# A change to a kernel

A Trainium2 kernel in raw Bass. Each change is traced through the code before it is run; then its result is given, and at the end why.

## The inputs

From the reference program:

~~~python
D_MODEL = 1024
BATCH = 1
SEQ = 512
DEPTH = 2
DEC_BATCH = 8
DEC_SEQ = 4
PAST_LEN = 2048
PAGE_SIZE = 128
MIX_WIDTH = D_MODEL
HEAD_DIM = 64
GLA_HEADS = 4
GLA_DV = (MIX_WIDTH // 2) // GLA_HEADS
GLA_DK = GLA_DV // 2
GLA_QK_W = GLA_HEADS * GLA_DK
GLA_V_W = GLA_HEADS * GLA_DV
GATE_RANK = 16
GATE_NORM = 16.0
GLA_CHUNK = 64
SWA_HEADS = (MIX_WIDTH - GLA_V_W) // HEAD_DIM
SWA_KV_HEADS = 2
SWA_GROUP = SWA_HEADS // SWA_KV_HEADS
SWA_Q_W = SWA_HEADS * HEAD_DIM
SWA_KV_W = SWA_KV_HEADS * HEAD_DIM
WINDOW = 128
ROT_DIM = HEAD_DIM // 4
ROPE_THETA = 500000.0
D_FF = 2816
EPS = 1e-6
IN_SPLITS = (GLA_QK_W, GLA_QK_W, GLA_V_W, GLA_V_W, GATE_RANK, SWA_Q_W, SWA_KV_W, SWA_KV_W)
IN_WIDTH = 2 * GLA_QK_W + 2 * GLA_V_W + GATE_RANK + SWA_Q_W + 2 * SWA_KV_W
kernel_name = 'hymba_gla_swa_macaron_step'
_drawn_inputs = setup_inputs
def setup_inputs(seed: int = 0) -> dict:
    key = jax.random.key(seed)
    ks = jax.random.split(key, 24)
    f32 = jnp.float32
    win_buf = min(WINDOW, PAST_LEN)
    def nrm(k, shape, scale):
        return jax.random.normal(k, shape, f32) * scale
    def gain(k, shape):
        return 1.0 + 0.02 * jax.random.normal(k, shape, f32)
    return {
        'x_prompt': nrm(ks[0], (BATCH, SEQ, D_MODEL), 1.0),
        'x_sample': nrm(ks[1], (DEC_BATCH, DEC_SEQ, D_MODEL), 1.0),
        'state_gla': nrm(ks[2], (DEPTH, DEC_BATCH, GLA_HEADS, GLA_DK, GLA_DV), 0.5),
        'cache_swa_k': nrm(ks[3], (DEPTH, DEC_BATCH, win_buf, SWA_KV_HEADS, HEAD_DIM), 1.0),
        'cache_swa_v': nrm(ks[4], (DEPTH, DEC_BATCH, win_buf, SWA_KV_HEADS, HEAD_DIM), 1.0),
        'norm_ffn1': gain(ks[5], (DEPTH, D_MODEL)),
        'w_ffn1_gu': nrm(ks[6], (DEPTH, D_MODEL, 2 * D_FF), D_MODEL ** -0.5),
        'w_ffn1_down': nrm(ks[7], (DEPTH, D_FF, D_MODEL), D_FF ** -0.5),
        'norm_mix': gain(ks[8], (DEPTH, D_MODEL)),
        'w_in': nrm(ks[9], (DEPTH, D_MODEL, IN_WIDTH), D_MODEL ** -0.5),
        'w_gate_up': nrm(ks[10], (DEPTH, GATE_RANK, GLA_QK_W), GATE_RANK ** -0.5),
        'b_gate': nrm(ks[11], (DEPTH, GLA_QK_W), 0.1),
        'gla_norm': gain(ks[12], (DEPTH, GLA_V_W)),
        'attn_sinks': nrm(ks[13], (DEPTH, SWA_HEADS), 0.5),
        'swa_norm': gain(ks[14], (DEPTH, SWA_Q_W)),
        'w_out': nrm(ks[15], (DEPTH, MIX_WIDTH, D_MODEL), MIX_WIDTH ** -0.5),
        'norm_ffn2': gain(ks[16], (DEPTH, D_MODEL)),
        'w_ffn2_gu': nrm(ks[17], (DEPTH, D_MODEL, 2 * D_FF), D_MODEL ** -0.5),
        'w_ffn2_down': nrm(ks[18], (DEPTH, D_FF, D_MODEL), D_FF ** -0.5),
        'norm_final': gain(ks[19], (D_MODEL,)),
    }
def setup_inputs(seed=0):
    import zlib
    import numpy as np
    out = dict(_drawn_inputs(seed))
    spreads = {}
    factors = {'norm_ffn1': 3.562,
     'gla_norm': 20.95,
     'attn_sinks': 4.601,
     'swa_norm': 12.931,
     'norm_ffn2': 6.334,
     'norm_final': 7.98}
    for name, (base, spread) in spreads.items():
        noise = np.random.default_rng([zlib.crc32(name.encode()), seed]).standard_normal(out[name].shape)
        drawn = base * np.exp(spread * noise) if base else spread * noise
        out[name] = __import__('jax').numpy.asarray(drawn.astype(out[name].dtype))
    for name, factor in factors.items():
        out[name] = (out[name] * factor).astype(out[name].dtype)
    return out
~~~

## The kernel

This version passes the check below. Parts that the changes do not touch are left out, as marked.

~~~python
from contextlib import ExitStack
import numpy as np
import concourse.bass as bass
from concourse import mybir
F32 = mybir.dt.float32
F32R = mybir.dt.float32r
I32 = mybir.dt.int32
ALU = mybir.AluOpType
ACT = mybir.ActivationFunctionType
AX_X = mybir.AxisListType.X
P = 128
D = 1024
DEPTH = 2
SEQ = 512
NB = 8
NT = 4
SAMP = NB * NT
T = SEQ + SAMP
TH = T // 2
KT = D // P
# ... lines 21 to 28 left out
NBLK = SEQ // WIN
GH = 4
DN_CH = -(-FT // KT)
CH_GU = 2 * FT
CH_FFN = CH_GU + KT * DN_CH
RING = 4
# ... lines 35 to 38 left out
CH_MIX = CH_IN + KT
CH_LAYER = 2 * CH_FFN + CH_MIX
# ... lines 41 to 43 left out
PHASE = FT // 2
N1 = PHASE - PLAIN
ND = KT // 2
GU2 = N1 + ND
NU = GU2 + PHASE + ND
# ... lines 49 to 51 left out
WB = KH * P
PB = PLAIN * P
PL_GU = 2 * PLAIN
# ... lines 55 to 58 left out
OPS = ["A11", "S1", "S2", "A12", "S4", "S3", "A22"]
SUMS = ["S1", "S3", "S2", "S4"]
POOL_LOW = ["A11", "A12", "S4", "S3", "A22"]
RHS = ["B11", "B21", "B22", "T2", "T3", "T4", "T1"]
PRODUCTS = {"A11": ("B11", 0, True), "S1": ("T1", 2, True), "S2": ("T2", 1, True), "A12": ("B21", 0, False),
            "S4": ("B22", 2, False), "S3": ("T3", 1, False), "A22": ("T4", 0, True)}
SETS = [PRODUCTS[op][0] for op in OPS]
B_ORDER = ["n11", "n12", "n13", "n14", "T1", "n21", "n22", "n23", "n24", "T2", "T3", "T4"]
SLAB = {"B11": 0, "B12": 1, "T1": 2, "B21": 3, "B22": 4, "T3": 5, "T2": 0, "T4": 1}
GU_PAIR = [2, 0, 1, 0, 1, 2]
HIGH_ORDER = ["B11", "T1", "B21", "B22", "T2", "T3", "T4"]
# ... lines 70 to 75 stand in the diff
def in_chunk(name):
    return IN_TILES.index(name)
def ring_slot(l, p):
# ... lines 79 to 146 left out
def trunk(nc, xT, stream, gains, lparams, wa1, wa2, cos_t, sin_t, swa_mask, samp_mask, gla_mask,
# ... lines 148 to 158 left out
    with ctx:
# ... lines 160 to 182 left out
        for l in range(DEPTH):
            last = (2 * ring_slot(l, PL_GU) + len(OPS)) % (2 * RING) * WB * 4
            s_tmp.append([sb(f"s_tmp{l}{i}", [P, WB], at=plan["at"] - (2 - i) * RING * KT * P * 4 + last)
                          for i in range(2)])
        pl_raw = sb("pl_raw", [P, PB], at=plan["at"])
        rs = sb("rs", [P, T])
# ... lines 189 to 192 left out
        ssum = sb("ssum", [P, T])
        ones = sb("ones", [P, P])
        ident = sb("ident", [P, P])
        lp = sb("lp", [P, 52])
        st = sb("st", [P, 2, 24])
        nsk = sb("nsk", [P, 10])
        eps = sb("eps", [P, 1])
# ... lines 200 to 203 left out
        ost = sb("ost", [P, NBLK * GH])
        assert plan["at"] <= nc.sbuf_usable_end, plan["at"]
        LG, BG, GG, SG, SK, SKS, LG1 = 0, 24, 26, 30, 34, 42, 44
# ... lines 207 to 260 left out
        ps = ctx.enter_context(nc.psum_tensor("ps", [P, 8, 512], F32))
        def pair(i):
            return ps[:, 2 * i:2 * i + 2, 0:TH]
        def halves(ap):
            return ap.rearrange("p (h n) -> p h n", h=2)
# ... lines 266 to 279 left out
        def bank(s, i):
            return ps[:, s % 2 * 3 + i, 0:TH]
# ... lines 282 to 285 left out
        def scratch(half, s):
            if s >= GU2 + PHASE:
                return [d_tmp[half][:, i, :] for i in range(4)]
            return [a_buf[:, 1, 0:TH], a_buf[:, 1, TH:T], ssum[:, 0:TH], ssum[:, TH:T]]
# ... lines 290 to 293 left out
        def down_before(l, half, s):
            return (2 * l + half) * 2 * ND + min(max(s - N1, 0), ND) + max(s - GU2 - PHASE, 0)
# ... lines 296 to 325 left out
        def sem(name):
            return ctx.enter_context(nc.semaphore(name))
# ... lines 328 to 350 left out
        pl_low = sem("pl_low")
        pl_done = sem("pl_done")
        copied = sem("copied")
        staged = sem("staged")
        rs_spread = sem("rs_spread")
# ... lines 356 to 359 left out
        u3_made = sem("u3_made")
        right_made = sem("right_made")
        unit_out = sem("unit_out")
        x_out = sem("x_out")
# ... lines 364 to 372 left out
        norm_summed = sem("norm_summed")
        norm_root = sem("norm_root")
# ... lines 375 to 377 left out
        part_sq = sem("part_sq")
# ... lines 379 to 382 left out
        rs_ready = sem("rs_ready")
        lp_loaded = sem("lp_loaded")
        x_loaded = [sem(f"x_loaded{n}") for n in range(KT)]
        start_loaded = sem("start_loaded")
# ... lines 387 to 392 stand in the diff
        states_stored = sem("states_stored")
        kv_stored = sem("kv_stored")
# ... lines 395 to 404 left out
        first, last = m[m_names[0]].num, m[m_names[-1]].num
# ... lines 406 to 415 left out
        def out_count(l, half, n):
            return (down_before(l, half, GU2 + PHASE) + n // 2) * 4 + (4 if n % 2 else 2)
        def pair_loads(l, half, s):
            return ((2 * l + half) * (NU // 2 + 1 - s % 2) + s // 2 + 1) * 16
        def first_down(s):
# ... lines 421 to 426 stand in the diff
            if stage == 0:
                return h_ready, k + 1
# ... lines 429 to 431 left out
            return part_low, part_count(l, p // 2, k, 1)
        block = ctx.enter_context(nc.Block())
        @block.sync
        def _(sp):
            def whole(l, p, c):
                n = l * PL_LAYER + p
                if n >= RAW:
                    sp.wait_ge(lo_ready, n + 1 - RAW)
                sp.dma_start(w_raw[:, p % RAW, :], stream[l * CH_LAYER + c]).then_inc(raw_loaded[p % RAW], 16)
            def block(l, half, s, name):
                part = 0 if name in ("A11", "A21") else WB
                src = l * CH_LAYER + half * (CH_FFN + CH_MIX) + (name[1] == "2")
                src += CH_GU + 3 * down_before(0, 0, s) if is_down(s) else 2 * tile_of(s)
                done = blk_loaded[name + "ab"[s % 2] if name == "A22" else name]
                sp.dma_start(source(name, s, l), stream[src, :, part:part + WB]).then_inc(done, 16)
            def after_sum(n, name):
                sp.wait_ge(sum_made, n * 4 + SUMS.index(name) + 1)
            def after_low(n, name):
                sp.wait_ge(pool_low, n * 5 + POOL_LOW.index(name) + 1)
            def unit_blocks(l, half, s):
                n = unit(l, half, s)
                if s == 0:
                    ch = l * PL_LAYER + half * PL_H1 + PL_GU
                    sp.wait_ge(lo_ready, ch - 1)
                    block(l, half, s, "A11")
                    block(l, half, s, "A12")
                    sp.wait_ge(lo_ready, ch)
# ... lines 459 to 472 left out
            def plain_block(l, half, s, i):
                d = down_before(l, half, s)
                src = l * CH_LAYER + half * (CH_FFN + CH_MIX) + CH_GU + 3 * down_before(0, 0, s) + 2
                sp.wait_ge(pl_low, 2 * d + i)
                sp.dma_start(pl_raw[:, :], stream[src, :, i * PB:(i + 1) * PB]).then_inc(pl_loaded, 16)
            def ffn_half(l, half):
# ... lines 479 to 489 left out
                if not half or l + 1 < DEPTH:
                    src = l * CH_LAYER + (CH_LAYER if half else CH_FFN)
                    after_sum(n, "S4")
                    after_low(n, "A12")
                    sp.dma_start(w_raw[:, 0, :], stream[src]).then_inc(raw_loaded[0], 16)
                    after_sum(n, "S3")
                    after_low(n, "A22")
                    sp.dma_start(w_raw[:, 1, :], stream[src + 1]).then_inc(raw_loaded[1], 16)
                plain_block(l, half, NU - 1, 1)
            whole(0, 0, 0)
            for n in range(X_ACT, KT):
                sp.dma_start(x[:, n, :], xT[:, n, :]).then_inc(x_loaded[n], 16)
            sp.dma_start(ident[:, :], ident_d).then_inc(start_loaded, 16)
            sp.dma_start(bm[:, :], bmask).then_inc(start_loaded, 16)
            for l in range(DEPTH):
                ffn_half(l, 0)
# ... lines 506 to 515 stand in the diff
            pool.memset(ones[:, :], 1.0).then_inc(ones_set, 1)
            def low(l, p):
                pool.wait_ge(hi_ready, l * PL_LAYER + p + 1)
# ... lines 519 to 529 left out
            def plain_low(l, half, s, i):
                pool.wait_ge(pl_high, 2 * down_before(l, half, s) + i + 1)
# ... lines 532 to 537 left out
                pool.tensor_tensor(pl_lo[i][:, :], pl_raw[:, :], pl_hi[i][:, :].bitcast(F32),
                                   ALU.subtract).then_inc(pl_low, 1)
# ... lines 540 to 589 left out
            def scale_s0():
                pool.wait_ge(m["go_done"], 1)
                for i in range(2):
                    part = s0[:, 4 * i:4 * i + 4, :, :]
                    decay = ebl[:, :, 8 + 4 * i:12 + 4 * i].rearrange("p g b -> p b g").unsqueeze(3)
                    pool.tensor_tensor(part, part, decay.to_broadcast([P, 4, 2, P]),
                                       ALU.mult).then_inc(m["s0_scaled"], 1)
            for l in range(DEPTH):
# ... lines 598 to 619 left out
                if l + 1 < DEPTH:
                    low(l + 1, 0)
                plain_low(l, 1, NU - 1, 1)
                add_square(l, 2, KT - 3)
                if l + 1 < DEPTH:
                    low(l + 1, 1)
                add_square(l, 2, KT - 2)
                if l + 1 < DEPTH:
# ... lines 628 to 633 stand in the diff
                cols = slice(col, col + P)
                for w, r in ((w_hi, rhs_hi), (w_lo, rhs_hi), (w_hi, rhs_lo)):
                    for hf in range(2):
                        ins = pe.matmul(dst[:, hf, :], w[:, slot, cols], r[:, hf * TH:(hf + 1) * TH],
                                        start=first and w is w_hi and r is rhs_hi,
                                        stop=last and r is rhs_lo)
# ... lines 640 to 669 left out
            def quarter_sum(j, squares, start, stop):
                return pe.matmul(ps[j * 32:(j + 1) * 32, 6, 0:QT], ones[:, 0:32], squares[:, j * QT:(j + 1) * QT],
                                 start=start, stop=stop, skip_group_check=True)
            def quarter_spread(j):
                return pe.matmul(ps[:, 6 + j // 2, j % 2 * QT:(j % 2 + 1) * QT],
                                 ident[:, j * 32:j * 32 + 1].to_broadcast([P, P]), nrt, start=True, stop=True)
            def norm_sum(phase):
                pe.wait_ge(ssum_ready, phase + 1)
# ... lines 678 to 699 stand in the diff
                    ins = quarter_spread(j)
                ins.then_inc(rs_spread, 1)
            def unit_product(l, half, s, op, ks=range(KH)):
# ... lines 703 to 706 left out
                for k in ks:
                    for w, side in ((hi, 0), (lo, 0), (hi, 1)):
                        ins = pe.matmul(bank(s, at), w[:, k * P:(k + 1) * P], moving[:, k, side, r, :],
# ... lines 710 to 712 left out
            def plain_product(s, i, at, hf):
                for k in range(PLAIN):
                    for w, side in ((pl_hi[i], 0), (pl_lo[i], 0), (pl_hi[i], 1)):
                        ins = pe.matmul(bank(s, at), w[:, k * P:(k + 1) * P], act_p[:, k, side, hf * TH:(hf + 1) * TH],
                                        start=False, stop=k == PLAIN - 1 and side == 1, skip_group_check=True)
                ins.then_inc(pl_done, 1)
# ... lines 719 to 723 left out
            def banks_free(l, half, s, op):
# ... lines 725 to 729 left out
                elif s >= 2 and is_down(s - 2):
                    if op == "A11" and s - 2 >= GU2 + PHASE and not is_final(l, half):
                        pe.wait_ge(part_low, part_count(l, half, 2 * (s - 2 - GU2 - PHASE) + 1, 1))
                    elif op == "A11":
                        pe.wait_ge(x_out, down_before(l, half, s - 1) * 4)
# ... lines 735 to 745 left out
            def act_wait(l, half, s, op, pair_at):
# ... lines 747 to 749 left out
                else:
                    pe.wait_ge(c_ready, n * 3 + {"A11": 1, "A12": 2, "S4": 2, "S3": 3, "A22": 3}[op])
            def window(l, half, s):
                n, d = unit(l, half, s), down_before(l, half, s)
                if first_down(s):
                    pe.wait_ge(act_ready, plains(l, half, tile_of(s - 1) // PHASE * PHASE + PLAIN - 1) + 1)
                    for op in OPS[0:3]:
                        operand_ready(n, op)
                        banks_free(l, half, s, op)
                        act_wait(l, half, s, "S3", NPAIR - 2)
                        act_wait(l, half, s, "S2", NPAIR - 2)
                        unit_product(l, half, s, op, range(NPAIR - 1))
                for op in OPS:
# ... lines 763 to 773 left out
                    elif op == "A22" and s >= GU2 + PHASE and not is_final(l, half):
                        pe.wait_ge(part_low, part_count(l, half, 2 * (s - GU2 - PHASE), 0))
                    elif op == "A22" and is_down(s):
                        pe.wait_ge(x_out, 4 * d + 1)
# ... lines 778 to 786 left out
                        act_wait(l, half, s, op, NPAIR - 1)
                    unit_product(l, half, s, op).then_inc(prod_done, 1)
# ... lines 789 to 794 stand in the diff
                        pe.wait_ge(pl_low, 2 * d + 2)
                        plain_product(s, 1, 0, 0)
                        pe.wait_ge(u3_made, n + 1)
                        plain_product(s, 1, 1, 1)
# ... lines 799 to 854 left out
            def mixer(l):
                ch = l * PL_LAYER + PL_MIX
                stage = l * 3 + 1
                for pos, (step, i) in enumerate(STEPS):
# ... lines 859 to 962 left out
                    elif step == "samp_t":
                        pe.wait_ge(m["normed"], len(UNITS) + 1)
                        pe.wait_ge(m["attn_out"], len(UNITS))
                        src = s_tile(0)
# ... lines 967 to 972 left out
                    elif step == "samp_o":
# ... lines 974 to 979 left out
                        for b in range(NB):
                            ins = pe.matmul(ps[:, 7, 0:2 * P].rearrange("p (g n) -> p g n", g=2)
# ... lines 982 to 984 left out
                                            skip_group_check=True)
# ... lines 986 to 1081 left out
                    elif step == "gs_o":
# ... lines 1083 to 1086 left out
                        for h in range(GH):
                            pr, hh = divmod(h, 2)
                            pe.matmul(ps[h * SAMP:(h + 1) * SAMP, 6, 0:P], atts[0:SAMP, hh, pr, :],
                                      v_tok[0:SAMP, 4, h * P:(h + 1) * P], start=True, stop=False,
                                      skip_group_check=True)
# ... lines 1092 to 1115 left out
                    elif step == "otr" and i == NBLK:
                        pe.wait_ge(m["o_out"], NBLK)
                        pe.transpose(ps[:, 6, 0:P], oS[:, :], ident[:, :]).then_inc(m["gtr_done"], 1)
                    elif step == "otr":
# ... lines 1120 to 1126 left out
                        for h in range(GH):
                            ins = pe.transpose(gla_out(i)[0][:, h, :], oT[:, i, h % 2, h // 2, :], ident[:, :])
                        ins.then_inc(m["otr_done"], 1)
                for n in range(KT):
# ... lines 1131 to 1134 left out
                    output_half(l, 1, n, pair((n + 2) % 4))
            pe.wait_ge(ones_set, 1)
            for l in range(DEPTH):
# ... lines 1138 to 1145 stand in the diff
                act.wait_ge(raw_loaded[p % RAW], l * (PL_LAYER // RAW * 16) + (p // RAW + 1) * 16)
                if freed is None:
                    act.wait_ge(chunk_done, l * PL_LAYER + p + 1 - RING)
                else:
                    act.wait_ge(prod_done, freed)
                act.activation(w_hi[:, ring_slot(l, p), :], w_raw[:, p % RAW, :], ACT.Copy).then_inc(hi_ready, 1)
            def square(l, n):
                act.wait_ge(x_ready, x_count(l, n))
                act.activation(h_mid[:, 0, n, :], pair((n + 2) % 4), ACT.Copy,
                               scale=lp[:, LG + KT + n:LG + KT + n + 1])
                if n >= 3:
                    act.wait_ge(sq_added, (l * 3 + 1) * (KT - 2) + n - 2)
                dst = ssum[:, :] if n == 0 else sq_buf[:, n % 2, :]
# ... lines 1159 to 1165 stand in the diff
                src = x[:, n, part] if is_final(l, half) else bank(s, at)
                if not is_final(l, half):
                    g = LG + p * KT + n
                    act.activation(hs[1 - half][:, 0, n, part], src, ACT.Copy, scale=lp[:, g:g + 1])
                if n >= 3:
                    act.wait_ge(sq_added, (l * 3 + p) * (KT - 2) + n - 2)
                dst = ssum[:, part] if n == 0 else d_sq[half][:, n % 2, part]
                act.activation(dst, src, ACT.Square).then_inc(part_sq, 1)
                if not is_final(l, half):
                    act.activation(x[:, n, part], src, ACT.Copy).then_inc(part_kept, 1)
# ... lines 1176 to 1181 stand in the diff
            def unit_high(l, half, s, op):
                n = unit(l, half, s)
                j = OPS.index(op)
# ... lines 1185 to 1191 left out
                elif op == "A22":
                    act.wait_ge(blk_loaded["A22" + "ab"[s % 2]], pair_loads(l, half, s))
                else:
                    act.wait_ge(blk_loaded[op], n * 16 + 16)
                act.activation(operand(w_hi, j, l), source(op, s, l), ACT.Copy).then_inc(op_high, 1)
            def plain_high(l, half, s, i):
                d = down_before(l, half, s)
                act.wait_ge(pl_loaded, (2 * d + i + 1) * 16)
                if not first_down(s):
                    act.wait_ge(pl_done, 4 * d - 2 + 2 * i)
                act.activation(pl_hi[i][:, :], pl_raw[:, :], ACT.Copy).then_inc(pl_high, 1)
            def act_part(l, half, f, src):
                act.wait_ge(a_made, tiles(l, half, f) + 1)
                act.activation(halves(act_p[:, f % PHASE, 0, :]), src, ACT.Copy).then_inc(act_high, 1)
            def left_part(l, half, s):
# ... lines 1207 to 1211 left out
                act.activation(b12_buf, bank(s, 1), ACT.Copy).then_inc(c_kept, 1)
                act.activation(act_c[half][:, j, 0, 0, :], bank(s, 0), ACT.Copy).then_inc(c_high, 1)
            def left_side(l, half, s):
# ... lines 1215 to 1217 left out
                act.activation(act_c[half][:, j, 0, 6, :], t1_buf, ACT.Copy).then_inc(c_high, 1)
# ... lines 1219 to 1254 left out
            def window(l, half, s):
                n, last = unit(l, half, s), s == NU - 1
# ... lines 1257 to 1282 left out
                if n:
                    act.wait_ge(u3_made, n)
                act.activation(scratch(half, s)[0], bank(s, 0), ACT.Copy).then_inc(copied, 1)
# ... lines 1286 to 1302 left out
                next_chunk(1, 4)
                if s >= GU2 + PHASE:
# ... lines 1305 to 1310 stand in the diff
                if not is_down(s):
                    act.wait_ge(t_made, n + 1)
                    act.activation(g_buf[:, 0, TH:T], g_buf[:, 0, TH:T], ACT.Silu).then_inc(silu_done, 1)
                elif s >= GU2 + PHASE:
                    out_part(l, half, s, 1)
                coming("S3")
                next_chunk(2, 6)
                coming("A22")
                next_chunk(3, 7)
            def ffn_half(l, half):
# ... lines 1321 to 1351 left out
                rhs_high(l, half, "T4")
                plain_silu(l, half, 2)
# ... lines 1354 to 1362 stand in the diff
                steps = [0]
                def link(ins):
# ... lines 1365 to 1367 left out
                for pos, (step, i) in enumerate(STEPS):
                    if step == "load":
                        act.wait_ge(pl_done, 4 * down_before(l, 1, 0))
# ... lines 1371 to 1392 left out
                    elif step == "vstr":
                        act.wait_ge(m["vst_done"], 1)
                        act.activation(vs_tok[:, 0:4, :], ps[:, 6, :].rearrange("p (b n) -> p b n", b=4),
                                       ACT.Copy).then_inc(m["vst_out"], 1)
                        act.activation(vs_tok[0:SAMP, 4, :], ps[0:SAMP, 7, 0:P],
                                       ACT.Copy).then_inc(m["vst_out"], 1)
# ... lines 1399 to 1481 left out
                    elif step == "s_norm":
                        act.wait_ge(m["ssum_done"], 1)
                        act.activation(halves(sq_tile(0)), pair(job_pair(JOBS.index("squares"))), ACT.Sqrt,
                                       bias=eps[:, :], scale=1.0 / (4 * P)).then_inc(m["s_root"], 1)
# ... lines 1486 to 1503 left out
                    elif step == "gs_o":
# ... lines 1505 to 1508 left out
                        act.activation(rt[:, 0:1], rt[:, 0:1], ACT.Sqrt, bias=eps[:, :],
                                       scale=1.0 / P).then_inc(m["go_root"], 1)
# ... lines 1511 to 1529 left out
            def first_high(q):
                act.wait_ge(raw_loaded[q % RAW], (q // RAW + 1) * 16)
                act.activation(w_hi[:, q, :], w_raw[:, q % RAW, :], ACT.Copy).then_inc(hi_ready, 1)
            first_high(0)
            act.wait_ge(lp_loaded, 16)
            for n in range(KT):
                act.wait_ge(x_loaded[n], 16)
                act.activation(h_end[:, 0, n, :], x[:, n, :], ACT.Copy,
                               scale=g_first[:, n:n + 1]).then_inc(h_high, 1)
            for n in range(KT):
                if n >= 4:
                    act.wait_ge(sq_folded, n - 2)
                act.activation(first_square(n), halves(x[:, n, :]), ACT.Square).then_inc(sq_ready, 1)
# ... lines 1543 to 1545 left out
            act.activation(ost[:, 0:1], eps[:, :], ACT.Sqrt)
            first_high(2)
            for l in range(DEPTH):
                if l:
                    act.wait_ge(part_low, part_count(l - 1, 1, KT - 1, 1))
                act.dma_start(lp[:, :], lparams[l]).then_inc(lp_loaded, 16)
# ... lines 1552 to 1558 stand in the diff
                return [8 + i if i < 8 else i - 8 if i < 16 else i for i in range(32)]
            def first_low(n):
                dve.wait_ge(h_high, n + 1)
                dve.scalar_tensor_tensor(out=h_end[:, 1, n, :], in0=x[:, n, :], scalar=g_first[:, n:n + 1],
                                         in1=h_end[:, 0, n, :].bitcast(F32), op0=ALU.mult,
# ... lines 1564 to 1570 left out
            def scale_ready(phase):
                dve.wait_ge(norm_root, phase + 1)
                dve.reciprocal(nrt, nrt).then_inc(rs_ready, 1)
# ... lines 1574 to 1579 left out
            def low_part_h(l, half, s, i):
                if s < GU2 + PHASE or is_final(l, half):
                    return
                t, hf, at = ((0, 0, 0), (0, 1, 2), (1, 0, 0), (1, 1, 1))[i]
                n = 2 * (s - GU2 - PHASE) + t
                g = LG + half * 2 * KT + n
                part = slice(hf * TH, (hf + 1) * TH)
                h = hs[1 - half]
                dve.wait_ge(part_kept, part_count(l, half, n, hf))
# ... lines 1589 to 1664 left out
            def right_low(l, half, s, i):
                n, j = pairs(l, half, tile_of(s)), place_of(tile_of(s))[1]
                dve.wait_ge(c_high, n * 5 + (4, 5)[i])
                part = slice(1, 3) if i == 0 else slice(4, 6)
# ... lines 1669 to 1695 left out
            def left_up(l, half, s):
                n = unit(l, half, s)
                dve.wait_ge(prod_done, n * 7 + 7)
                dve.wait_ge(u3_made, n + 1)
                dve.tensor_tensor(bank(s, 0), bank(s, 0), scratch(half, s)[3], ALU.add).then_inc(unit_out, 1)
                dve.wait_ge(unit_out, n + 1)
                dve.wait_ge(right_made, n + 1)
            def make_w(l, half, s):
# ... lines 1704 to 1707 left out
                if n:
                    dve.wait_ge(right_made, n)
                dve.tensor_tensor(w, bank(s, 2), p1, ALU.add).then_inc(w_made, 1)
            def make_v(l, half, s):
# ... lines 1712 to 1716 left out
                dve.tensor_tensor(v, bank(s, 1), p1, ALU.subtract).then_inc(v_made, 1)
            def make_u3(l, half, s):
                n = unit(l, half, s)
                p1, _, _, u3 = scratch(half, s)
                dve.wait_ge(prod_done, n * 7 + 6)
                if n:
                    dve.wait_ge(unit_out, n)
                dve.tensor_tensor(u3, bank(s, 1), p1, ALU.subtract).then_inc(u3_made, 1)
            def make_right(l, half, s):
                n = unit(l, half, s)
                dve.wait_ge(u3_made, n + 1)
                dve.wait_ge(w_made, n + 1)
                dve.tensor_tensor(bank(s, 1), bank(s, 1), scratch(half, s)[1], ALU.subtract).then_inc(right_made, 1)
            def add_out(l, half, s, n, hf, at):
                part = x[:, n, hf * TH:(hf + 1) * TH]
                out = bank(s, at) if s >= GU2 + PHASE and not is_final(l, half) else part
                dve.scalar_tensor_tensor(out=out, in0=bank(s, at), scalar=0.5, in1=part, op0=ALU.mult,
                                         op1=ALU.add).then_inc(x_out, 1)
            def down_tile(s):
                return 2 * ((s - N1) if s < GU2 else s - GU2 - PHASE)
# ... lines 1737 to 1742 stand in the diff
                dve.wait_ge(unit_out, n + 1)
                add_out(l, half, s, t, 0, 0)
                dve.wait_ge(pl_done, 4 * d + 4)
                make_right(l, half, s)
                dve.wait_ge(right_made, n + 1)
                add_out(l, half, s, t, 1, 1)
                low_part_h(l, half, s, 2)
            def window(l, half, s):
                n, last = unit(l, half, s), s == NU - 1
# ... lines 1752 to 1810 left out
                if is_down(s):
                    t = down_tile(s)
# ... lines 1813 to 1824 stand in the diff
                    dve.wait_ge(v_made, n + 1)
                    dve.wait_ge(a_made, tiles(l, half, tile_of(s)))
                    dve.tensor_tensor(g_buf[:, 0, TH:T], bank(s, 2), scratch(half, s)[2],
                                      ALU.subtract).then_inc(t_made, 1)
                    make_u3(l, half, s)
                    make_right(l, half, s)
            def ffn_half(l, half):
                scale_ready(l * 3 + half * 2)
# ... lines 1833 to 1862 left out
                drain(l, half, NU - 1)
                low_part_h(l, half, NU - 1, 3)
            def mixer(l):
# ... lines 1866 to 1899 left out
                for pos, (step, i) in enumerate(STEPS):
# ... lines 1901 to 1911 left out
                    elif step == "evac":
                        name = JOBS[i]
                        src = pair(job_pair(i))
# ... lines 1915 to 1951 left out
                    elif step == "samp_q":
                        src = qS[:, :, SEQ:T].rearrange("p j (b t) -> p j b t", t=NT)
# ... lines 1954 to 1957 left out
                    elif step == "score":
# ... lines 1959 to 1965 left out
                        src = ps[:, 4:6, :].rearrange("p b n -> p (b n)").rearrange("p (a n) -> p a n", a=4)
# ... lines 1967 to 2050 left out
                    elif step == "gs_att":
# ... lines 2052 to 2054 left out
                        for hh in range(2):
                            link(dve.memset(qd[hh][:, :, :], 0.0))
                            rows = slice(hh * HD, (hh + 1) * HD)
                            first, last = qd_data(hh)
# ... lines 2059 to 2072 left out
                    elif step == "gs_kv":
                        dve.wait_ge(m["s0_scaled"], i + 1)
                        dve.wait_ge(m["gkv_done"], i + 1)
                        part = s0[:, 4 * i:4 * i + 4, :, :].rearrange("p b g n -> p b (g n)")
# ... lines 2077 to 2097 left out
                    elif step == "smix":
                        dve.scalar_tensor_tensor(out=qS[:, i, :], in0=qS[:, i, :],
                                                 scalar=lp[:, SG + i:SG + i + 1], in1=sq_tile(0),
                                                 op0=ALU.mult, op1=ALU.mult).then_inc(m["mix_made"], 1)
# ... lines 2102 to 2122 left out
                def evacuate(n):
                    out_done(1, n)
                    out = pair((n + 2) % 4)
                    dve.tensor_tensor(out, out, halves(x[:, n, :]), ALU.add).then_inc(x_ready, 1)
# ... lines 2127 to 2134 left out
            dve.memset(eps[:, :], EPS).then_inc(eps_set, 1)
# ... lines 2136 to 2138 left out
            for n in range(1, KT):
                first_fold(n)
            for l in range(DEPTH):
# ... lines 2142 to 2162 stand in the diff
    pos = np.concatenate([np.arange(SEQ), np.tile(PAST + np.arange(NT), NB)]).astype(np.float32)
    ang = (pos[:, None] * inv[None, :].astype(np.float32)).astype(np.float32).T
    cos_t, sin_t = np.ones((2, HD, T), np.float32), np.zeros((2, HD, T), np.float32)
# ... lines 2166 to 2196 left out
        for half, n in enumerate(("1", "2")):
# ... lines 2198 to 2211 left out
        rows = [4 * P + h * HD + d for j in range(4) for h in (j, 4 + j) for d in range(HD)]
# ... lines 2213 to 2271 left out
~~~

## The check

Each version is built for the chip and then run in the instruction-level simulator with its race detector on. The run must end, and the outputs must be finite and agree with the reference within bounds. A version can fail by a data race, a semaphore race, a deadlock, NaN or inf, wrong values, a read of memory that it has not written, or a refusal by the build. The simulator fills memory that was never written with NaN and refuses most reads of bytes that still belong to an earlier tile.

## Change 1, to the kernel above

~~~diff
--- before.py
+++ after.py
@@ -70,6 +70,10 @@
 DVE_SETS = ["B11", "T2", "T3", "T4"]
 POOL_SETS = ["T1", "B21", "B22"]
 QT = T // 4
+ET = T // 8
+Y_POOL = [5, 6, 7]
+Y_PIECES = [(0, 1), (1, 1), (2, 1), (3, 1), (0, 0), (1, 0), (2, 0), (3, 0), (4, None)]
+Y_SIDE = [(5, 1), (6, 1), (7, 1), (5, 0), (6, 0), (7, 0)]
 JOBS = ["kS", "qS0", "qS1", "vS", "a", "qS2", "qS3", "z0", "kG0", "z1", "kG1", "qG0", "qG1",
         "vG0", "vG1", "vG2", "vG3", "rG0", "rG1", "squares", "rG2", "rG3"] + [f"out{n}" for n in range(KT)]
 UNITS = [(b, jj) for jj in range(2) for b in range(NBLK)]
@@ -387,6 +391,10 @@
         ones_set = sem("ones_set")
         eps_set = sem("eps_set")
         y_ready = sem("y_ready")
+        y_side = sem("y_side")
+        y_scaled = sem("y_scaled")
+        y_rows = sem("y_rows")
+        y_spread = sem("y_spread")
         y_stored = sem("y_stored")
         caches_moved = sem("caches_moved")
         mixer_left = sem("mixer_left")
@@ -421,6 +429,12 @@
             return s in (N1, GU2 + PHASE)
         def is_final(l, half):
             return half == 1 and l + 1 == DEPTH
+        def out_place(l, half, s, i):
+            if is_final(l, half) and s == NU - 1:
+                return ((0, 0, 0), (0, 1, 2), (1, 1, 1), (1, 0, 0))[i]
+            return ((0, 0, 0), (0, 1, 2), (1, 0, 0), (1, 1, 1))[i]
+        def y_part(ap, n, hf):
+            return ap[:, n, :] if hf is None else ap[:, n, hf * TH:(hf + 1) * TH]
         def part_count(l, half, t, hf):
             return ((2 * l + half) * KT + t) * 2 + hf + 1
         def h_tile(stage, k):
@@ -506,10 +520,23 @@
                 for q in range(2, CH_MIX):
                     whole(l, PL_MIX + q, CH_FFN + q)
                 ffn_half(l, 1)
-            for n in range(KT):
-                sp.wait_ge(y_ready, n + 1)
-                sp.dma_start(y_d[:, n, :], x[:, n, :]).then_inc(y_stored, 16)
-            sp.wait_ge(y_stored, KT * 16)
+            def store_piece(i):
+                n, hf = Y_PIECES[i]
+                sp.wait_ge(y_ready, i + 1)
+                sp.dma_start(y_part(y_d, n, hf), y_part(x, n, hf)).then_inc(y_stored, 16)
+            def store_side(i):
+                n, hf = Y_SIDE[i]
+                sp.wait_ge(y_side, i + 1)
+                sp.dma_start(y_part(y_d, n, hf), y_part(x, n, hf)).then_inc(y_stored, 16)
+            store_piece(0)
+            store_piece(1)
+            store_side(0)
+            store_piece(2)
+            store_side(1)
+            store_piece(3)
+            for i in range(4, len(Y_PIECES)):
+                store_piece(i)
+            sp.wait_ge(y_stored, (len(Y_PIECES) + len(Y_SIDE)) * 16)
             sp.wait_ge(caches_moved, DEPTH * 32)
         @block.gpsimd
         def _(pool):
@@ -628,6 +655,11 @@
                     low(l + 1, 2)
                     low(l + 1, 3)
                     add_square(l, 2, KT - 1)
+            for i, (n, hf) in enumerate(Y_SIDE):
+                pool.wait_ge(y_scaled, n - Y_POOL[0] + 1)
+                pool.wait_ge(y_rows, 2 - hf)
+                pool.tensor_tensor(y_part(x, n, hf), y_part(x, n, hf), rs[:, hf * TH:(hf + 1) * TH],
+                                   ALU.mult).then_inc(y_side, 1)
         @block.tensor
         def _(pe):
             def product(dst, slot, col, rhs_hi, rhs_lo, first, last):
@@ -678,22 +710,24 @@
                 for j in range(4):
                     ins = quarter_sum(j, ssum[:, :], True, True)
                 ins.then_inc(norm_summed, 1)
-            def final_sum():
+            def final_sum(hf):
                 squares = d_sq[1][:, (KT - 1) % 2, :]
                 pe.wait_ge(sq_added, DEPTH * 3 * (KT - 2))
-                for j in range(4):
-                    quarter_sum(j, ssum[:, :], True, False)
-                for hf in range(2):
-                    pe.wait_ge(part_sq, part_count(DEPTH - 1, 1, KT - 1, hf))
-                    for j in range(2 * hf, 2 * hf + 2):
-                        ins = quarter_sum(j, squares, False, True)
+                pe.wait_ge(part_sq, part_count(DEPTH - 1, 1, KT - 1, 1 - hf))
+                for src in (ssum[:, :], squares):
+                    for j in range(4):
+                        at = hf * TH + j * ET
+                        ins = pe.matmul(ps[j * 32:(j + 1) * 32, 6 + hf, 0:ET], ones[:, 0:32], src[:, at:at + ET],
+                                        start=src is not squares, stop=src is squares, skip_group_check=True)
                 ins.then_inc(norm_summed, 1)
-            def final_spread():
-                pe.wait_ge(rs_ready, DEPTH * 3 + 1)
-                for j in range(4):
-                    ins = quarter_spread(j)
-                    if j % 2:
-                        ins.then_inc(rs_spread, 1)
+            def final_spread(hf):
+                pe.wait_ge(rs_ready, DEPTH * 3 + 2 - hf)
+                for at, spread in ((6 + hf, rs_spread), (hf, y_spread)):
+                    for j in range(4):
+                        ins = pe.matmul(ps[:, at, j * ET:(j + 1) * ET],
+                                        ident[:, j * 32:j * 32 + 1].to_broadcast([P, P]),
+                                        rs[:, hf * ET:(hf + 1) * ET], start=True, stop=True)
+                    ins.then_inc(spread, 1)
             def norm_spread(phase):
                 pe.wait_ge(rs_ready, phase + 1)
                 for j in range(4):
@@ -789,6 +823,14 @@
                     if is_down(s) and op == "A12":
                         pe.wait_ge(pl_low, 2 * d + 1)
                         plain_product(s, 0, 0, 0)
+                    elif is_final(l, half) and s == NU - 1:
+                        if op == "S3":
+                            plain_product(s, 0, 2, 1)
+                            pe.wait_ge(pl_low, 2 * d + 2)
+                            pe.wait_ge(u3_made, n + 1)
+                            plain_product(s, 1, 1, 1)
+                        elif op == "A22":
+                            plain_product(s, 1, 0, 0)
                     elif is_down(s) and op == "S4":
                         plain_product(s, 0, 2, 1)
                     elif is_down(s) and op == "A22":
@@ -1138,8 +1180,9 @@
                 ffn_half(l, 0)
                 mixer(l)
                 ffn_half(l, 1)
-            final_sum()
-            final_spread()
+            for hf in (1, 0):
+                final_sum(hf)
+                final_spread(hf)
         @block.scalar
         def _(act):
             def high_part(l, p, freed=None):
@@ -1159,7 +1202,7 @@
                 act.activation(halves(dst), pair((n + 2) % 4), ACT.Square).then_inc(sq_made, 1)
                 act.activation(halves(x[:, n, :]), pair((n + 2) % 4), ACT.Copy).then_inc(x_kept, 1)
             def out_part(l, half, s, i):
-                t, hf, at = ((0, 0, 0), (0, 1, 2), (1, 0, 0), (1, 1, 1))[i]
+                t, hf, at = out_place(l, half, s, i)
                 n, p = 2 * (s - GU2 - PHASE) + t, half * 2
                 part = slice(hf * TH, (hf + 1) * TH)
                 act.wait_ge(x_out, down_before(l, half, s) * 4 + i + 1)
@@ -1176,6 +1219,18 @@
             def root(phase):
                 act.wait_ge(norm_summed, phase + 1)
                 act.activation(nrt, ps[:, 6, 0:QT], ACT.Sqrt, bias=eps[:, :], scale=1.0 / D).then_inc(norm_root, 1)
+            def final_root(hf):
+                act.wait_ge(norm_summed, DEPTH * 3 + 2 - hf)
+                part = rs[:, hf * ET:(hf + 1) * ET]
+                act.activation(part, ps[:, 6 + hf, 0:ET], ACT.Sqrt, bias=eps[:, :], scale=1.0 / D).then_inc(norm_root, 1)
+            def final_rows(hf):
+                act.wait_ge(y_spread, 2 - hf)
+                act.activation(rs[:, hf * TH:(hf + 1) * TH], ps[:, hf, 0:TH], ACT.Copy).then_inc(y_rows, 1)
+            def y_gain(n):
+                g = LG + 2 * KT + n
+                act.wait_ge(x_out, down_before(DEPTH - 1, 1, NU - 1 - (KT - 1 - n) // 2) * 4 + 2 + n % 2 * 2)
+                act.wait_ge(part_sq, part_count(DEPTH - 1, 1, n, 1))
+                act.activation(x[:, n, :], x[:, n, :], ACT.Copy, scale=lp[:, g:g + 1]).then_inc(y_scaled, 1)
             def rs_copy(phase):
                 act.wait_ge(rs_spread, phase + 1)
                 act.activation(halves(rs[:, :]), pair(3), ACT.Copy).then_inc(rs_copied, 1)
@@ -1305,6 +1360,9 @@
                     if s == GU2 + PHASE:
                         act.wait_ge(lp_loaded, l * 16 + 32)
                     out_part(l, half, s, 0)
+                    if is_final(l, half) and last:
+                        act.activation(ost[:, 0:1], eps[:, :], ACT.Sqrt)
+                        y_gain(Y_POOL[0])
                 coming("S4")
                 if not last and is_down(s + 1):
                     plain_high(l, half, s + 1, 0)
@@ -1354,9 +1412,10 @@
                 unit_high(l, half, 0, "S3")
                 for s in range(NU):
                     window(l, half, s)
+                out_part(l, half, NU - 1, 2)
                 if is_final(l, half):
-                    act.activation(ost[:, 0:1], eps[:, :], ACT.Sqrt)
-                out_part(l, half, NU - 1, 2)
+                    y_gain(Y_POOL[1])
+                    final_root(1)
                 out_part(l, half, NU - 1, 3)
             def mixer(l):
                 c0 = PL_MIX
@@ -1552,7 +1611,14 @@
                 ffn_half(l, 0)
                 mixer(l)
                 ffn_half(l, 1)
-            root(DEPTH * 3)
+            y_gain(Y_POOL[2])
+            final_rows(1)
+            final_root(0)
+            final_rows(0)
+            for i in range(2, len(Y_SIDE)):
+                n, hf = Y_SIDE[i]
+                act.wait_ge(y_side, i + 1)
+                act.dma_start(y_part(y_d, n, hf), y_part(x, n, hf)).then_inc(y_stored, 16)
         @block.vector
         def _(dve):
             def rope_swap():
@@ -1737,6 +1803,16 @@
             def drain(l, half, s):
                 n, d = unit(l, half, s), down_before(l, half, s)
                 t = down_tile(s) + 1
+                if is_final(l, half) and s == NU - 1:
+                    dve.wait_ge(pl_done, 4 * d + 3)
+                    make_right(l, half, s)
+                    dve.wait_ge(right_made, n + 1)
+                    add_out(l, half, s, t, 1, 1)
+                    dve.wait_ge(pl_done, 4 * d + 4)
+                    dve.tensor_tensor(bank(s, 0), bank(s, 0), scratch(half, s)[3], ALU.add).then_inc(unit_out, 1)
+                    dve.wait_ge(unit_out, n + 1)
+                    add_out(l, half, s, t, 0, 0)
+                    return
                 dve.wait_ge(pl_done, 4 * d + 3)
                 dve.wait_ge(u3_made, n + 1)
                 dve.tensor_tensor(bank(s, 0), bank(s, 0), scratch(half, s)[3], ALU.add).then_inc(unit_out, 1)
@@ -1813,12 +1889,15 @@
                     dve.wait_ge(pl_done, 4 * d + 1)
                     add_out(l, half, s, t, 0, 0)
                     low_part_h(l, half, s, 0)
+                    if is_final(l, half) and last:
+                        make_u3(l, half, s)
                     dve.wait_ge(pl_done, 4 * d + 2)
                     dve.wait_ge(v_made, n + 1)
                     dve.tensor_tensor(bank(s, 2), bank(s, 2), scratch(half, s)[2], ALU.subtract).then_inc(t_made, 1)
                     dve.wait_ge(t_made, n + 1)
                     add_out(l, half, s, t, 1, 2)
-                    make_u3(l, half, s)
+                    if not (is_final(l, half) and last):
+                        make_u3(l, half, s)
                     low_part_h(l, half, s, 1)
                 else:
                     dve.wait_ge(prod_done, n * 7 + 5)
@@ -2142,21 +2221,26 @@
                 ffn_half(l, 0)
                 mixer(l)
                 ffn_half(l, 1)
-            scale_ready(DEPTH * 3)
-            def final_part(n, hf=None):
+            def final_inverse(hf):
+                part = rs[:, hf * ET:(hf + 1) * ET]
+                dve.wait_ge(norm_root, DEPTH * 3 + 2 - hf)
+                dve.reciprocal(part, part).then_inc(rs_ready, 1)
+            def final_part(i):
+                n, hf = Y_PIECES[i]
                 g = LG + 2 * KT + n
-                part, rows = (halves(x[:, n, :]), pair(3)) if hf is None else \
-                    (x[:, n, hf * TH:(hf + 1) * TH], ps[:, 6 + hf, 0:TH])
-                return dve.scalar_tensor_tensor(out=part, in0=part, scalar=lp[:, g:g + 1], in1=rows,
-                                                op0=ALU.mult, op1=ALU.mult)
+                part, rows = (halves(x[:, n, :]), pair(3)) if hf is None else (y_part(x, n, hf), ps[:, 6 + hf, 0:TH])
+                dve.scalar_tensor_tensor(out=part, in0=part, scalar=lp[:, g:g + 1], in1=rows,
+                                         op0=ALU.mult, op1=ALU.mult).then_inc(y_ready, 1)
+            final_inverse(1)
             dve.wait_ge(rs_spread, DEPTH * 3 + 1)
-            final_part(0, 0)
-            final_part(1, 0)
+            final_part(0)
+            final_part(1)
+            final_inverse(0)
+            final_part(2)
+            final_part(3)
             dve.wait_ge(rs_spread, DEPTH * 3 + 2)
-            final_part(0, 1).then_inc(y_ready, 1)
-            final_part(1, 1).then_inc(y_ready, 1)
-            for n in range(2, KT):
-                final_part(n).then_inc(y_ready, 1)
+            for i in range(4, len(Y_PIECES)):
+                final_part(i)
 def constants():
     half = HD // 8
     inv = np.power(np.float32(500000.0), -np.arange(half, dtype=np.float32) * np.float32(2.0 / (2 * half)))
~~~

### Trace

1. Hunks, in order.
- Constants: `ET = T // 8` (544/8 = 68), `Y_PIECES` (9 items), `Y_SIDE` (6 items).
- Four new semaphores: `y_side`, `y_scaled`, `y_rows`, `y_spread`.
- `out_place` swaps the last two outputs of the final unit. `y_part` slices x or y_d.
- SP: 9 piece stores and 2 side stores, then a wait for 15*16.
- Pool: six in-place multiplies of x by `rs`.
- PE: `final_sum(hf)` in bank 6+hf; `final_spread(hf)` in banks 6+hf and hf.
- PE window: the plain products of the last unit are reordered.
- ACT: `out_part` uses `out_place`; new `final_root`, `final_rows`, `y_gain`; the Sqrt preload moves; four DMAs.
- DVE: new drain branch, `make_u3` moved earlier, new final tail.

2. Which banks does the last unit use? D_FF is 2816, so FT is 22 and PHASE 11. `NU = GU2 + PHASE + ND` gives 30 - PLAIN. `pair_loads` counts NU//2+1 even units and NU//2 odd ones, so NU is odd and NU-1 is even. `bank(s, i)` is therefore bank 0, 1 or 2. The new spread targets, banks 1 and 0, are banks of that unit, and step 6 checks them.

3. PE order in the last unit, with d and n its counts. A12, then plain(0,0,0) gives pl_done 4d+1. S4 has no plain product now. S3 gives prod_done 7n+6, then plain(0,2,1) gives 4d+2. PE waits for pl_low 2d+2 and u3_made n+1, then plain(1,1,1) gives 4d+3. A22, then plain(1,0,0), gives 4d+4.
Can PE and DVE block each other? DVE waits for 4d+1, does the tile 6 low output (x_out 4d+1), then `make_u3`, which needs prod_done 7n+6 and unit_out n. Neither needs a later plain product. DVE then takes 4d+2 for bank 2 and does x_out 4d+2. A22's printed wait, x_out 4d+1, is met before that. There is no cycle between the two.

4. Could pl_low 2d+2, now required before A22, hang? It needs SP's `plain_block(.., 1)`, ACT's `plain_high` and Pool's `plain_low`. ACT's call site for the last unit is in omitted lines. Its hold is pl_done 4d, met by the previous unit. A hold on prod_done 7n+7 in front of it would block. `next_chunk(3, 7)` stands in the window, and its body is unseen. In this half no next layer exists to load (`if not half or l + 1 < DEPTH` on SP). Pool places `plain_low` before add_square 5 and 6. Nothing printed forms a cycle.

5. Are the bank values right? S3 accumulates in bank 1. u3 reads bank 1 after prod_done 7n+6 and before plain(1,1,1), because PE waits `u3_made, n + 1`. PE writes bank 2 during that read, a different bank. DVE's work on bank 2 waits for 4d+2. In the drain, `make_right` waits for 4d+3 and edits bank 1 while PE writes bank 0 for A22. After 4d+4, DVE adds u3 into bank 0. u3 completion was waited for inside `make_right`. Plain products use start=False on bits set by the preceding product, and DVE writes do not alter those bits. The outputs are x_out 4d+3 for hf 1 and 4d+4 for hf 0. `out_place` gives i=2 as (1,1,1) and i=3 as (1,0,0), which matches.

6. Final sum. `part_count(1,1,7,0)` is 63 and `(..,1)` is 64. ACT's 63rd increment is now the hf=1 square, and `final_sum(1)` waits for 63 through `1 - hf`. `final_sum(0)` waits for 64. sq_added 36 leaves only tile 7 outside ssum. Each j covers hf*272 + j*68 over 68 columns in its own quadrant: start=True with ssum, then False with `squares`. The identity test works on the one `squares` object. Four starts in four quadrants do not clear each other.
The spread to bank 1 follows part_sq 63, whose x_out came after DVE read bank 1. Bank 0 likewise follows 64. Row 32j is picked by the ident column, and four 68-column writes fill 272. A later start clears bits in the bank but leaves the data, which suffices where nothing accumulates.

7. Tail collisions. `final_sum(0)` writes bank 6 while DVE reads bank 7 (pieces 0 to 3 are hf 1). `final_spread(0)` writes banks 6 and 0; ACT by then has read bank 6, through norm_root and rs_ready 8, and has finished bank 1 for `final_rows(1)`. Pieces 4 to 8 read banks 6 and 7 after rs_spread 8, while ACT reads bank 0. No bank is shared at one time.

8. The `rs` bytes. Roots take columns 68..135 (hf 1) and 0..67 (hf 0). `final_rows(1)` writes 272..543, apart from both. `final_rows(0)` writes 0..271, over both root areas. Does a reader remain? y_spread 2 comes from the last spread matmul, after PE read 68..135 and 0..67, and DVE's reciprocals precede that. Pool reads 272..543 after y_rows 1 and 0..271 after y_rows 2. All rows of banks 6+hf are written by the four quadrants, so the root reads nothing unwritten. Earlier `rs` readers in the gate/up work come before x_out on DVE.

9. Semaphore counts. norm_summed, norm_root, rs_ready and rs_spread stand at 6 and reach 7 for hf 1 and 8 for hf 0; `DEPTH * 3 + 2 - hf` agrees. y_rows and y_spread reach 1, then 2. y_scaled is 1, 2, 3 for tiles 5, 6, 7. y_stored gets 9 + 2 from SP and 4 from ACT, 15*16 in all, and is waited for only as a total.

10. Does `y_gain` spoil a square? Tile 5 waits for x_out after all four outputs of unit NU-2 and for part_sq 60; tile 6 for 4d+2 and 62; tile 7 for 4d+4 and 64. These squares must stand earlier on ACT, or it waits on itself. Tiles 6 and 7: `out_part` 1, 2 and 3 are printed ahead. Tile 5's call is in omitted lines, but `out_part(NU-1, 0)` has to follow it for part_sq counts to hold. Pool adds squares from d_sq, not x. The gain is column 16+n of lp, the column DVE uses.

11. ACT blocks on `final_root(1)` before output 3. norm_summed 7 needs part_sq 63, sq_added 36 (Pool, part_sq 62) and PE finishing A22, none of which needs output 3. DVE's drain needs only PE. Then 64 follows. SP's `store_side(0)` waits on Pool, which needs y_scaled 1 and y_rows 1, then side 1 in order; no other engine waits for SP's stores. ACT's DMAs wait for y_side 3 to 6, so every stored half is complete.

12. Operand rules: Pool touches SBUF only; DVE has one PSUM tensor input; ACT may issue DMAs. The Sqrt preload writes `ost[:, 0:1]`, whose readers were in the mixer; later Copy and Square are filler functions of table sets.

13. Weighing: no printed line yields a fault. The riskiest new access is the spread into banks 1 and 0, closed by `pe.wait_ge(part_sq, part_count(DEPTH - 1, 1, KT - 1, 1 - hf))`. What remains is the unseen place of `plain_high` for the last unit, where a hang would be the likeliest failure. The forecast is a pass.

Verdict before the run: it passes the check (chance of passing: 84 in 100).

### Result

The version passed the check. It also gave the right result on a Trainium2 chip.

## Why change 1 passed

A near version failed with a data race:

~~~text
PsumBankConflict: PSUM bank conflict (core 0): Activation READ(ps) and the earlier DVE READ(ps) both use PSUM bank 7, partitions 0-31, and nothing orders them: the earlier instruction is DVE instruction #2469 and engine Activation is only synchronized with DVE instructions through #2467.
[cut]
~~~

From that version to this one:

~~~diff
--- before.py
+++ after.py
@@ -395,4 +395,5 @@
         y_scaled = sem("y_scaled")
         y_rows = sem("y_rows")
+        y_spread = sem("y_spread")
         y_stored = sem("y_stored")
         caches_moved = sem("caches_moved")
@@ -722,8 +723,10 @@
             def final_spread(hf):
                 pe.wait_ge(rs_ready, DEPTH * 3 + 2 - hf)
-                for j in range(4):
-                    ins = pe.matmul(ps[:, 6 + hf, j * ET:(j + 1) * ET], ident[:, j * 32:j * 32 + 1].to_broadcast([P, P]),
-                                    rs[:, hf * ET:(hf + 1) * ET], start=True, stop=True)
-                ins.then_inc(rs_spread, 1)
+                for at, spread in ((6 + hf, rs_spread), (hf, y_spread)):
+                    for j in range(4):
+                        ins = pe.matmul(ps[:, at, j * ET:(j + 1) * ET],
+                                        ident[:, j * 32:j * 32 + 1].to_broadcast([P, P]),
+                                        rs[:, hf * ET:(hf + 1) * ET], start=True, stop=True)
+                    ins.then_inc(spread, 1)
             def norm_spread(phase):
                 pe.wait_ge(rs_ready, phase + 1)
@@ -1222,6 +1225,6 @@
                 act.activation(part, ps[:, 6 + hf, 0:ET], ACT.Sqrt, bias=eps[:, :], scale=1.0 / D).then_inc(norm_root, 1)
             def final_rows(hf):
-                act.wait_ge(rs_spread, DEPTH * 3 + 2 - hf)
-                act.activation(rs[:, hf * TH:(hf + 1) * TH], ps[:, 6 + hf, 0:TH], ACT.Copy).then_inc(y_rows, 1)
+                act.wait_ge(y_spread, 2 - hf)
+                act.activation(rs[:, hf * TH:(hf + 1) * TH], ps[:, hf, 0:TH], ACT.Copy).then_inc(y_rows, 1)
             def y_gain(n):
                 g = LG + 2 * KT + n
~~~

The tail is most easily broken where the row scales have two readers. DVE's `final_part` reads them from `ps[:, 6 + hf, 0:TH]` or `pair(3)`. ACT's `final_rows` copies them to `rs` for Pool, which cannot read PSUM.

The near version had ACT read `ps[:, 6 + hf, 0:TH]` behind the same `rs_spread` count that releases DVE. For hf 1 both read bank 7, and nothing orders ACT after DVE's pieces. The message names this kind of pair, an Activation READ and a DVE READ of bank 7; likely `final_rows(1)` and one of `final_part(0)` to `final_part(3)`.

The rule comes from the message and the Trainium skill's PSUM page: two engines on one bank and quadrant collide even when both only read.

Here `for at, spread in ((6 + hf, rs_spread), (hf, y_spread))` makes a second copy, and ACT waits `y_spread, 2 - hf` and reads bank hf. DVE keeps banks 6 and 7. Banks 1 and 0 were outputs of the last unit. Each is free because `final_sum(hf)` waits for part_sq 63 or 64, whose ACT square waits for the x_out of that bank's `add_out`; `final_spread(hf)` then waits for rs_ready.

The trace in hindsight. The forecast was right. Step 7 decided it: DVE on banks 6 and 7, ACT on bank 1 and then bank 0, with step 6 closing the reuse of banks 1 and 0. Step 7 did not name the shared read that the second spread removes, yet its check covers it. The counts recompute: part_sq 63 and 64, sq_added 36, y_stored 15*16, roots in columns 68..135 and 0..67.

Step 4 rested on the unseen place of `plain_high` for the last unit; step 10 on the unseen output call for tile 5; step 8 on unseen earlier readers of `rs`; step 12 on unseen readers of `ost`. The pass settles the hang doubt of step 4 and the order doubted in step 10 for this program.

To carry over. When a change gives a PSUM result a second reader on another engine, check that the two reads are ordered or use different banks, and for a copy placed in a reused bank, follow the waits back to that bank's last reader.
